# A change to a kernel

A Trainium2 kernel in Tile. Each change is traced through the code before it is run; then its result is given, and at the end why.

## The inputs

From the reference program:

~~~python
D_MODEL = 1024
BATCH = 1
SEQ = 256
DEPTH = 1
HEAD_DIM = 64
N_HEADS_DIL = 8
N_HEADS_RET = 8
W_DIL = N_HEADS_DIL * HEAD_DIM
W_RET = N_HEADS_RET * HEAD_DIM
MIX_WIDTH = W_DIL + W_RET
N_IN = 3 * W_DIL + 4 * W_RET
IN_SPLITS = (W_DIL, 2 * W_DIL, 3 * W_DIL, 3 * W_DIL + W_RET, 3 * W_DIL + 2 * W_RET, 3 * W_DIL + 3 * W_RET)
DILATED_PATTERNS = ((128, 1), (512, 4), (2048, 16))
BAND_BLOCK = 128
ROPE_THETA = 500000.0
ROT_DIM = HEAD_DIM // 4
RET_THETA = 10000.0
RET_CHUNK = 128
N_MEM = 256
N_HEADS_MEM = 4
MEM_HEAD_DIM = D_MODEL // N_HEADS_MEM
N_EXPERTS = 32
TOP_K = 4
D_FF_EXPERT = D_MODEL
SWIGLU_LIMIT = 7.0
SWIGLU_ALPHA = 1.702
MOE_BLOCK = 256
LN_EPS = 1e-5
DEEPNORM_ALPHA = (2 * DEPTH) ** 0.25
DEEPNORM_BETA = (8 * DEPTH) ** -0.25
kernel_name = "hybrid_dilated_retention_moe_block"
~~~

The reference program's inputs, by name, type and shape:

~~~text
x: float32 [1, 256, 1024]
mem: float32 [1, 256, 1024]
w_in: float32 [1, 1024, 3584]
ret_norm_g: float32 [1, 8, 64]
w_out: float32 [1, 1024, 1024]
ln1_g: float32 [1, 1024]
ln1_b: float32 [1, 1024]
mem_wq: float32 [1, 1024, 1024]
mem_wk: float32 [1, 1024, 1024]
mem_wv: float32 [1, 1024, 1024]
mem_wo: float32 [1, 1024, 1024]
ln2_g: float32 [1, 1024]
ln2_b: float32 [1, 1024]
router_w: float32 [1, 1024, 32]
router_b: float32 [1, 32]
w_gate: float32 [1, 32, 1024, 1024]
b_gate: float32 [1, 32, 1024]
w_up: float32 [1, 32, 1024, 1024]
b_up: float32 [1, 32, 1024]
w_down: float32 [1, 32, 1024, 1024]
b_down: float32 [1, 32, 1024]
ln3_g: float32 [1, 1024]
ln3_b: float32 [1, 1024]
~~~

## The kernel

This version passes the check below.

~~~python
from contextlib import ExitStack
import numpy as np
import concourse.bass as bass
import concourse.tile as tile
from concourse import mybir
from concourse.masks import make_identity
F32 = mybir.dt.float32
F32R = mybir.dt.float32r
BF16 = mybir.dt.bfloat16
I32 = mybir.dt.int32
U32 = mybir.dt.uint32
AF = mybir.ActivationFunctionType
ALU = mybir.AluOpType
AX = mybir.AxisListType
PSUM = bass.MemoryType.PSUM
P = 128
S = 256
D = 1024
NE = 32
NPAIR = NE // 2
CAP = 64
KC = D // P
N8 = 21
N4 = 7
AHEAD = 3
NLOOP = 4
SHIFT = 10000
WARM0 = 9
EPS = 1e-5
ALPHA = 2.0 ** 0.25
LIMIT = 7.0
SWI = 1.702
QA, KA, VA, QR, KR, VR, GR = range(7)
def host_consts():
    def rope(theta, half):
        inv = (1.0 / (np.float32(theta) ** (np.arange(half, dtype=np.float32) / np.float32(half)))).astype(np.float32)
        ang = np.arange(S, dtype=np.float32)[:, None] * inv[None, :]
        c, s = np.cos(ang).astype(np.float32), np.sin(ang).astype(np.float32)
        return np.concatenate([c, -s, s], axis=1)
    rot = np.concatenate([rope(500000.0, 8), rope(10000.0, 32)], axis=1)
    rot = rot.reshape(2, P, 120).transpose(1, 0, 2).reshape(P, 240)
    q = np.arange(P)[:, None]
    dist = P + q - np.arange(S)[None, :]
    n = (dist <= 128).astype(np.float64) + (dist % 4 == 0) + (dist % 16 == 0)
    n = np.where(dist >= 0, n, 0.0)
    mask = np.where(n > 0, np.log(np.maximum(n, 1.0)), -1e30)
    lg = np.log1p(-(2.0 ** (-5.0 - np.arange(8))))
    diff = np.arange(S)[None, :] - np.arange(P)[:, None]
    decay = np.where(diff[:, None, :] >= 0,
                     np.exp(lg[None, :, None] * np.maximum(diff, 0)[:, None, :]), 0.0) * 0.125
    up = (np.arange(P)[:, None] < np.arange(P)[None, :])
    return {
        "c_att": np.ascontiguousarray(np.concatenate([rot, mask], axis=1), dtype=np.float32),
        "c_decay": np.ascontiguousarray(decay, dtype=np.float32),
        "c_upper": np.ascontiguousarray(up, dtype=np.float32),
    }
def bcast_row(ap, n):
    return bass.AP(tensor=ap.tensor, offset=ap.offset, ap=[[0, P], [1, n]])
def hybrid_block(tc, I, out, dbg=None):
    with ExitStack() as ctx:
        _body(tc, tc.nc, ctx, I, out, dbg or {})
def _body(tc, nc, ctx, I, out, dbg):
    const = ctx.enter_context(tc.tile_pool(name="const", bufs=1))
    p8 = ctx.enter_context(tc.tile_pool(name="p8", bufs=N8))
    p4 = ctx.enter_context(tc.tile_pool(name="p4", bufs=N4))
    sm = ctx.enter_context(tc.tile_pool(name="sm", bufs=2))
    mm = ctx.enter_context(tc.tile_pool(name="mm", bufs=3, space=PSUM))
    tr = ctx.enter_context(tc.tile_pool(name="tr", bufs=2, space=PSUM))
    manual = ExitStack()
    manual.enter_context(tc.manual_schedule())
    live = [0]
    reserve = [0]
    def tile8(shape, dt=F32, weight=False):
        live[0] += 1
        assert live[0] <= N8, live
        if not weight and reserve[0]:
            reserve[0] -= 1
        return p8.tile([P] + shape, dt, name="t8", tag="t8")
    def free8(n=1, keep=0):
        live[0] -= n
        reserve[0] += keep
    def tile4(shape, dt=F32):
        return p4.tile([P] + shape, dt, name="t4", tag="t4")
    def mm_tile():
        return mm.tile([P, 1024], F32, name="mm", tag="mm")
    def tr_tile():
        return tr.tile([P, 512], F32, name="tr", tag="tr")
    def tr4():
        return tr_tile().rearrange("p (c s) -> p c s", c=4)
    def dump(name, ap):
        if name in dbg:
            nc.gpsimd.dma_start(out=dbg[name], in_=ap)
    def split(h, l, src):
        nc.scalar.copy(out=h, in_=src)
        nc.vector.tensor_sub(out=l, in0=src, in1=h.bitcast(F32))
    tok = [slice(0, P), slice(P, S)]
    half = [slice(0, 512), slice(512, 1024)]
    chunks = []
    def block_view(w, c0):
        return w.rearrange("(k p) d -> p k d", p=P)[:, :, c0:c0 + 512]
    def add_block(w, c0, halves=(0, 1)):
        for i in halves:
            chunks.append(block_view(w, c0)[:, 4 * i:4 * i + 4, :])
    w_in = I["w_in"][0]
    blocks = []
    for j in (QA, KA, QR, KR, VA, VR, GR):
        add_block(w_in, 512 * j)
    for i in range(2):
        for c in range(2):
            add_block(I["w_out"][0], 512 * c, (i,))
    add_block(I["mem_wk"][0], 0)
    add_block(I["mem_wk"][0], 512)
    add_block(I["mem_wq"][0], 0)
    add_block(I["mem_wq"][0], 512)
    add_block(I["mem_wv"][0], 0)
    add_block(I["mem_wv"][0], 512)
    for i in range(2):
        for c in range(2):
            add_block(I["mem_wo"][0], 512 * c, (i,))
    NPRE = len(chunks)
    def rows(n, e, kk):
        return I[n][0, e].rearrange("(k p) d -> p k d", p=P)[:, 2 * kk:2 * kk + 2, :]
    for pr in range(NPAIR):
        for n in ("w_gate", "w_up", "w_down"):
            for kk in range(4):
                for e in range(2):
                    chunks.append(rows(n, 2 * pr + e, kk))
    del chunks[-16:]
    def add_cols(n, c0, cn, *parts):
        for ks in parts:
            vs = [I[n][0, NE - 2 + e].rearrange("(k p) d -> p k d", p=P)[:, ks[0]:ks[-1], c0:c0 + cn] for e in range(2)]
            chunks.extend([(vs, [(a - ks[0], b - ks[0]) for a, b in zip(ks, ks[1:])]), None])
    for c in range(2):
        add_cols("w_up", 512 * c, 512, (0, 4), (4, 8))
    add_cols("w_down", 0, 512, (0, 4), (4, 6, 8))
    add_cols("w_down", 512, 256, (0, 4, 8))
    add_cols("w_down", 768, 256, (0, 4, 6, 8))
    wt = []
    def load_next():
        src = chunks[len(wt)]
        if isinstance(src, tuple):
            ts = [tile8(list(v.shape[1:]), weight=True) for v in src[0]]
            wt.extend(ts)
            for k0, k1 in src[1]:
                for t, v in zip(ts, src[0]):
                    nc.sync.dma_start(out=t[:, k0:k1, :], in_=v[:, k0:k1, :])
            return
        t = tile8(list(src.shape[1:]), weight=True)
        wt.append(t)
        nc.sync.dma_start(out=t, in_=src)
    def pump(upto=None):
        while len(wt) < len(chunks) and live[0] + reserve[0] + isinstance(chunks[len(wt)], tuple) < N8 and (upto is None or len(wt) < upto):
            load_next()
    nsplit = [0]
    ready = {}
    def do_split(weight=True):
        n = nsplit[0]
        nsplit[0] += 1
        c, j = divmod(n, 2)
        if c >= NPRE:
            return
        while len(wt) <= c:
            load_next()
        w = tile8([2, 2, 512], F32R, weight=weight)
        split(w[:, 0], w[:, 1], wt[c][:, 2 * j:2 * j + 2, :])
        if j == 1:
            free8()
        ready[n] = (w[:, 0], w[:, 1])
    used = [0]
    kept = [0]
    def step(keep=False):
        n = used[0]
        used[0] += 1
        if not keep:
            free8(kept[0])
            kept[0] = 0
        kept[0] += 1
        while nsplit[0] <= n + AHEAD:
            do_split(not keep)
        pump()
        return ready.pop(n)
    at = {}
    def when(n, *fs):
        at.setdefault(n, []).extend(fs)
    def run_at(n):
        for f in at.pop(n, ()):
            f()
    def mm3(ps, lh, ll, rh, rl, start, stop):
        nc.tensor.matmul(ps, lh, rh, start=start, stop=False)
        nc.tensor.matmul(ps, lh, rl, start=False, stop=False)
        nc.tensor.matmul(ps, ll, rh, start=False, stop=stop)
    def nat_step(ps, a, w, k0, ts=(0, 1)):
        for t in ts:
            for k in range(2):
                kk = k0 + k
                mm3(ps[:, t, :], a[0][:, kk, tok[t]], a[1][:, kk, tok[t]], w[0][:, k, :], w[1][:, k, :],
                    kk == 0, kk == KC - 1)
    def t_step(ps, a, w, k0):
        for k in range(2):
            kk = k0 + k
            for c in range(4):
                cs = slice(c * P, (c + 1) * P)
                mm3(ps[:, c, :], w[0][:, k, cs], w[1][:, k, cs], a[0][:, kk, :], a[1][:, kk, :],
                    kk == 0 and c % 2 == 0, kk == KC - 1 and c % 2 == 1)
    def block(kind, a):
        ps = mm_tile()
        ps = ps.rearrange("p (t d) -> p t d", t=2) if kind is nat_step else ps.rearrange("p (c s) -> p c s", c=4)
        for i in range(4):
            kind(ps, a, step(), 2 * i)
            run_at(used[0] - 1)
        return ps
    x_raw = tile8([KC, S])
    xs = (tile8([KC, S], F32R), tile8([KC, S], F32R))
    decay = tile8([8, S])
    att = tile4([1008])
    js = [slice(2 * j, 2 * j + 2) for j in range(4)]
    w_first = [tile8([4, 512], weight=True) for _ in range(2)]
    wt.extend(w_first)
    def load_x(k):
        nc.sync.dma_start(out=x_raw[:, k, :], in_=I["xT"][:, k, :])
    def load_w(c, k):
        nc.sync.dma_start(out=w_first[c][:, k, :], in_=chunks[c][:, k, :])
    def split_x(k, h=nc.scalar.copy):
        h(out=xs[0][:, k, :], in_=x_raw[:, k, :])
        nc.vector.tensor_sub(out=xs[1][:, k, :], in0=x_raw[:, k, :], in1=xs[0][:, k, :].bitcast(F32))
    for k in (slice(0, 1), slice(1, 2), js[1]):
        load_x(k)
        load_w(0, k)
    for j in range(2):
        load_x(js[2 + j])
        load_w(1, js[j])
    ones = const.tile([P, P], BF16, name="ones")
    nc.vector.memset(ones, 1.0)
    def warm(n):
        pt = tr4()
        for i in range(n):
            nc.tensor.matmul(pt, ones, ones[:, None, :].to_broadcast([P, 4, P]), start=(i == 0), stop=(i == n - 1))
    warm(WARM0)
    load_next()
    nc.sync.dma_start(out=att[:, 0:496], in_=I["c_att"])
    nc.sync.dma_start(out=att[:, 496:1008], in_=bcast_row(I["ret_norm_g"], 512))
    reserve[0] = 7
    pump()
    nc.sync.dma_start(out=decay, in_=I["c_decay"])
    rot = att[:, 0:240].rearrange("p (t d) -> p t d", t=2)
    mask = att[:, 240:496]
    retg = att[:, 496:1008]
    ident = const.tile([P, P], F32, name="ident")
    make_identity(nc, ident)
    half_neg = const.tile([P, 8], F32, name="half_neg")
    nc.gpsimd.memset(half_neg, -0.5)
    w = tile8([2, 2, 512], F32R, weight=True)
    for k in range(2):
        k1 = slice(k, k + 1)
        split_x(k1, nc.vector.tensor_copy)
        split(w[:, 0, k1], w[:, 1, k1], w_first[0][:, k1, :])
    ready[0] = (w[:, 0], w[:, 1])
    nsplit[0] = 1
    split_x(js[1])
    do_split()
    split_x(js[2])
    do_split()
    split_x(js[3])
    free8()
    def rsqrt_eps(o, var, n):
        nc.vector.tensor_scalar_add(out=o, in0=var, scalar1=EPS)
        nc.gpsimd.tensor_tensor(out=o, in0=o, in1=half_neg[:, :n], op=ALU.pow)
    T = {}
    def rotate(ps, dst, t, c0, hf, add):
        n = 2 * hf
        c = rot[:, t, c0:c0 + hf]
        s = rot[:, t, c0 + hf:c0 + 3 * hf]
        ab = tile4([2, 512])
        a = ab[:, 0, 0:8 * n].rearrange("p (h d) -> p h d", h=8)
        b = ab[:, 1, 0:8 * n].rearrange("p (h d) -> p h d", h=8)
        v = ps.rearrange("p (h d) -> p h d", d=64)
        o = dst.rearrange("p (h d) -> p h d", d=64)
        nc.vector.tensor_tensor(out=a.rearrange("p h (a d) -> p h a d", a=2),
                                in0=v[:, :, 0:n].rearrange("p h (a d) -> p h a d", a=2),
                                in1=c[:, None, None, :].to_broadcast([P, 8, 2, hf]), op=ALU.mult)
        nc.vector.tensor_tensor(out=b[:, :, 0:hf], in0=v[:, :, hf:n],
                                in1=s[:, None, 0:hf].to_broadcast([P, 8, hf]), op=ALU.mult)
        nc.vector.tensor_tensor(out=b[:, :, hf:n], in0=v[:, :, 0:hf],
                                in1=s[:, None, hf:n].to_broadcast([P, 8, hf]), op=ALU.mult)
        add.tensor_tensor(out=o[:, :, 0:n], in0=a, in1=b, op=ALU.add)
    def rotated(name, dil):
        ps = T.pop("ps")
        T[name] = tile4([2, 512])
        for t in range(2):
            if dil:
                nc.scalar.copy(out=T[name][:, t, :], in_=ps[:, t, :])
                rotate(ps[:, t, :], T[name][:, t, :], t, 0, 8, nc.vector)
            else:
                rotate(ps[:, t, :], T[name][:, t, :], t, 24, 32, nc.gpsimd)
    def to_t(name, o, i):
        if o not in T:
            T[o] = tile8([2, 4, S])
        for t in range(2):
            pt = tr4()
            for c in range(4):
                nc.tensor.transpose(pt[:, c, :], T[name][:, t, c * P:(c + 1) * P], ident)
            nc.scalar.copy(out=T[o][:, i, :, tok[t]], in_=pt)
    def dil_scores(t, g):
        nk = P * (t + 1)
        qk = T["qk_a"]
        ps = mm_tile()[:, 0:4 * nk].rearrange("p (h k) -> p h k", h=4)
        r = slice(g * 64, g * 64 + 64)
        for i in range(4):
            nc.tensor.matmul(ps[:, i, :], qk[r, 0, i, tok[t]], qk[r, 1, i, 0:nk],
                             start=(i % 2 == 0 if t else i == 0), stop=(i % 2 == 1 if t else i == 3))
        s = tile4([4, nk])
        st = sm.tile([P, 12], F32, name="st", tag="st", bufs=3)
        m = mask[:, S - nk:S]
        nc.vector.scalar_tensor_tensor(out=s, in0=ps, scalar=0.125, in1=m[:, None, :].to_broadcast([P, 4, nk]),
                                       op0=ALU.mult, op1=ALU.add)
        nc.vector.tensor_reduce(out=st[:, 0:4], in_=s, axis=AX.X, op=ALU.max, negate=True)
        T["s", t, g] = s, st
    def dil_exp(t, g):
        s, st = T["s", t, g]
        for i in range(4):
            nc.scalar.activation(out=s[:, i, :], in_=s[:, i, :], func=AF.Exp, bias=st[:, i:i + 1],
                                 accum_out=st[:, 4 + i:5 + i])
    def dil_norm(t, g):
        s, st = T["s", t, g]
        nc.vector.reciprocal(out=st[:, 8:12], in_=st[:, 4:8])
        nc.vector.tensor_tensor(out=s, in0=s, in1=st[:, 8:12].unsqueeze(2).to_broadcast([P, 4, P * (t + 1)]),
                                op=ALU.mult)
    def dil_t(t, g):
        if ("pT", g) not in T:
            T["pT", g] = tile8([4, 384])
        s, st = T["s", t, g]
        for kt in range(t + 1):
            pt = tr4()
            for i in range(4):
                nc.tensor.transpose(pt[:, i, :], s[:, i, kt * P:(kt + 1) * P], ident)
            c0 = (t if kt == 0 else 2) * P
            nc.scalar.copy(out=T["pT", g][:, :, c0:c0 + P], in_=pt)
    def ret_scores(g):
        sT = T["sT", g] = tile8([4, 384])
        qk = T["qk_r"]
        p0 = mm_tile().rearrange("p (h k) -> p h k", h=4)
        p1 = tr4()
        r = slice(g * 64, g * 64 + 64)
        for i in range(4):
            nc.tensor.matmul(p0[:, i, :], qk[r, 1, i, 0:P], qk[r, 0, i, :], start=(i % 2 == 0), stop=(i % 2 == 1))
        for i in range(4):
            nc.tensor.matmul(p1[:, i, :], qk[r, 1, i, P:S], qk[r, 0, i, P:S], start=(i == 0), stop=(i == 3))
        nc.vector.tensor_tensor(out=sT[:, :, 0:S], in0=p0, in1=decay[:, g::2, :], op=ALU.mult)
        nc.vector.tensor_tensor(out=sT[:, :, S:384], in0=p1, in1=decay[:, g::2, 0:P], op=ALU.mult)
    def values(i):
        if i == 0:
            T["v"] = tile8([2, 2, 512])
        nc.scalar.copy(out=T["v"][:, i], in_=T.pop("ps"))
    def dil_out(g):
        v = T["v"]
        po = mm_tile()[:, 0:512].rearrange("p (c s) -> p c s", c=2)
        for i in range(2):
            for e in range(2):
                hd = 4 * g + 2 * i + e
                r = slice(e * 64, e * 64 + 64)
                vs = slice(hd * 64, hd * 64 + 64)
                pT = T["pT", e]
                nc.tensor.matmul(po[r, i, :], v[:, 0, 0, vs], pT[:, hd // 2, 0:S], start=(i == 0), stop=False)
                nc.tensor.matmul(po[r, i, P:S], v[:, 0, 1, vs], pT[:, hd // 2, S:384],
                                 start=False, stop=(i == 1))
        if g == 0:
            T["mix"] = (tile8([KC, S], F32R), tile8([KC, S], F32R))
        mix = T["mix"]
        split(mix[0][:, 2 * g:2 * g + 2, :], mix[1][:, 2 * g:2 * g + 2, :], po)
    def ret_out(t):
        v = T["v"]
        pr = mm_tile()[:, 0:512]
        for hd in range(8):
            hs = slice(hd * 64, hd * 64 + 64)
            sg = T["sT", hd % 2][:, hd // 2]
            nc.tensor.matmul(pr[:, hs], sg[:, tok[t]], v[:, 1, 0, hs], start=(hd == 0), stop=(t == 0 and hd == 7))
            if t:
                nc.tensor.matmul(pr[:, hs], sg[:, S:384], v[:, 1, 1, hs], start=False, stop=(hd == 7))
        pr3 = pr.rearrange("p (h d) -> p h d", d=64)
        if t == 0:
            T["r1"] = tile4([2, 8, 64])
        r1 = T["r1"][:, t]
        st = sm.tile([P, 24], F32, name="rst", tag="rst")
        nc.vector.tensor_reduce(out=st[:, 0:8], in_=pr3, axis=AX.X, op=ALU.add)
        nc.vector.tensor_scalar_mul(out=st[:, 0:8], in0=st[:, 0:8], scalar1=1.0 / 64)
        nc.vector.tensor_tensor(out=r1, in0=pr3, in1=st[:, 0:8].unsqueeze(2).to_broadcast([P, 8, 64]),
                                op=ALU.subtract)
        T["r", t] = r1, st
    def ret_var(t):
        r1, st = T["r", t]
        r2 = tile4([8, 64])
        nc.scalar.activation(out=r2, in_=r1, func=AF.Square)
        nc.vector.tensor_reduce(out=st[:, 8:16], in_=r2, axis=AX.X, op=ALU.add)
        nc.vector.tensor_scalar_mul(out=st[:, 8:16], in0=st[:, 8:16], scalar1=1.0 / 64)
        rsqrt_eps(st[:, 16:24], st[:, 8:16], 8)
    def ret_scale(t):
        r1, st = T["r", t]
        nc.vector.tensor_tensor(out=r1, in0=r1, in1=st[:, 16:24].unsqueeze(2).to_broadcast([P, 8, 64]),
                                op=ALU.mult)
        r1f = r1.rearrange("p h d -> p (h d)")
        nc.gpsimd.tensor_tensor(out=r1f, in0=r1f, in1=retg, op=ALU.mult)
    def gates():
        gps = T.pop("ps")
        gr = T["gr"] = tile4([2, 512])
        nc.scalar.activation(out=gr, in_=gps, func=AF.Sigmoid)
        nc.vector.tensor_tensor(out=gr, in0=gr, in1=gps, op=ALU.mult)
    def ret_gate(t):
        r1f = T["r", t][0].rearrange("p h d -> p (h d)")
        nc.vector.tensor_tensor(out=r1f, in0=r1f, in1=T["gr"][:, t, :], op=ALU.mult)
    def ret_t(t):
        r1f = T["r", t][0].rearrange("p h d -> p (h d)")
        mix = T["mix"]
        pt = tr4()
        for c in range(4):
            nc.tensor.transpose(pt[:, c, :], r1f[:, c * P:(c + 1) * P], ident)
        split(mix[0][:, 4:8, tok[t]], mix[1][:, 4:8, tok[t]], pt)
    when(5, lambda: to_t("qa", "qk_a", 0))
    when(9, lambda: to_t("ka", "qk_a", 1))
    when(10, lambda: dil_scores(1, 0))
    when(11, lambda: dil_exp(1, 0), lambda: dil_scores(0, 0))
    when(12, lambda: dil_exp(0, 0), lambda: dil_norm(1, 0))
    when(13, lambda: to_t("qr", "qk_r", 0), lambda: dil_norm(0, 0))
    when(14, lambda: dil_t(1, 0), lambda: dil_scores(1, 1))
    when(15, lambda: dil_t(0, 0), lambda: dil_exp(1, 1))
    when(16, lambda: dil_scores(0, 1), lambda: dil_norm(1, 1))
    when(17, lambda: to_t("kr", "qk_r", 1), lambda: dil_exp(0, 1), lambda: free8())
    when(18, lambda: dil_norm(0, 1), lambda: ret_scores(0))
    when(19, lambda: dil_t(1, 1), lambda: ret_scores(1), lambda: free8(2, 2))
    when(20, lambda: dil_t(0, 1))
    when(22, lambda: dil_out(0))
    when(23, lambda: dil_out(1), lambda: free8(2))
    when(24, lambda: ret_out(0))
    when(25, lambda: ret_var(0), lambda: ret_out(1))
    when(26, lambda: ret_var(1), lambda: ret_scale(0), lambda: free8(3, 2))
    when(27, lambda: ret_scale(1))
    for name, f in (("qa", lambda: rotated("qa", True)), ("ka", lambda: rotated("ka", True)),
                    ("qr", lambda: rotated("qr", False)), ("kr", lambda: rotated("kr", False)),
                    ("va", lambda: values(0)), ("vr", lambda: values(1)), ("gr", gates)):
        T["ps"] = block(nat_step, xs)
        f()
    free8(2)
    mixs = T["mix"]
    x_nat = tile8([2, D])
    nc.sync.dma_start(out=x_nat, in_=I["x"].rearrange("(t p) d -> p t d", p=P))
    xn = [x_nat[:, t, :] for t in range(2)]
    m_raw = tile8([KC, S])
    nc.sync.dma_start(out=m_raw, in_=I["memT"])
    def ln_params(i):
        g, b = tile4([D]), tile4([D])
        for t, n in ((g, "g"), (b, "b")):
            nc.sync.dma_start(out=t, in_=bcast_row(I[f"ln{i}_{n}"], D))
        return g, b
    ms = (tile8([KC, S], F32R), tile8([KC, S], F32R))
    reserve[0] += 1
    def split_m(j):
        nc.scalar.copy(out=ms[0][:, js[j], :], in_=m_raw[:, js[j], :])
        nc.gpsimd.tensor_sub(out=ms[1][:, js[j], :], in0=m_raw[:, js[j], :], in1=ms[0][:, js[j], :].bitcast(F32))
    class Norm:
        def __init__(self, o, g, b):
            self.o, self.g, self.b = o, g, b
            self.bs = sm.tile([P, 2, 4, 6], F32, name="bs", tag="bs")
            self.mv = sm.tile([P, 2, 4], F32, name="mv", tag="mv")
        def take(self, t, c, ps):
            y = self.o[t][:, half[c]]
            nc.vector.scalar_tensor_tensor(out=y, in0=y, scalar=ALPHA, in1=ps,
                                           op0=ALU.mult, op1=ALU.add)
            nc.vector.bn_stats(out=self.bs[:, t, c, :], in_=y)
        def stats(self, t, cs):
            for q in range(cs.start // 256, cs.stop // 256):
                nc.vector.bn_stats(out=self.bs[:, t, q, :], in_=self.o[t][:, 256 * q:256 * q + 256])
        def rstd(self, t, n=2):
            mv = self.mv[:, t, :]
            nc.vector.bn_aggr(out=mv[:, 0:2], in_=self.bs[:, t, 0:n])
            rsqrt_eps(mv[:, 2:3], mv[:, 1:2], 1)
        def plain(self, t):
            mv = self.mv[:, t, :]
            nc.vector.tensor_scalar(out=mv[:, 3:4], in0=mv[:, 0:1], scalar1=mv[:, 2:3], scalar2=-1.0,
                                    op0=ALU.mult, op1=ALU.mult)
            for c in range(2):
                y = self.o[t][:, half[c]]
                nc.scalar.activation(out=y, in_=y, func=AF.Identity, scale=mv[:, 2:3], bias=mv[:, 3:4])
        def center(self, t):
            for c in range(2):
                y = self.o[t][:, half[c]]
                nc.vector.scalar_tensor_tensor(out=y, in0=y, scalar=self.mv[:, t, 0:1], in1=self.g[:, half[c]],
                                               op0=ALU.subtract, op1=ALU.mult)
        def scale(self, t, each=None):
            for c in range(2):
                y = self.o[t][:, half[c]]
                nc.vector.scalar_tensor_tensor(out=y, in0=y, scalar=self.mv[:, t, 2:3], in1=self.b[:, half[c]],
                                               op0=ALU.mult, op1=ALU.add)
                if each:
                    each(t, c)
        def finish(self, t, each=None):
            self.rstd(t, 4)
            self.center(t)
            self.scale(t, each)
    def pair_blocks(a, before_last):
        pss = [mm_tile().rearrange("p (t d) -> p t d", t=2) for _ in range(2)]
        for c in range(2):
            for i in range(2):
                nat_step(pss[c], a, step(), 2 * i)
                run_at(used[0] - 1)
        before_last()
        return pss
    for j in range(4):
        when(32 + j, lambda j=j: split_m(j))
    when(29, lambda: ret_gate(0), lambda: ret_gate(1))
    when(30, lambda: ret_t(0))
    when(31, lambda: ret_t(1))
    g1, b1 = ln_params(1)
    pss = pair_blocks(mixs, lambda: None)
    n1 = Norm(xn, g1, b1)
    for c in range(2):
        for i in range(2):
            nat_step(pss[c], mixs, step(), 4 + 2 * i)
            run_at(used[0] - 1)
        for t in range(2):
            n1.take(t, c, pss[c][:, t, :])
            if c:
                n1.rstd(t)
    dump("mixT", mixs[0].bitcast(F32))
    free8(3)
    x1s = (tile8([KC, S], F32R), tile8([KC, S], F32R))
    def x1_t(t):
        for j in range(2):
            pt = tr4()
            for c in range(4):
                nc.tensor.transpose(pt[:, c, :], xn[t][:, (4 * j + c) * P:(4 * j + c + 1) * P], ident)
            split(x1s[0][:, 4 * j:4 * j + 4, tok[t]], x1s[1][:, 4 * j:4 * j + 4, tok[t]], pt)
    kmT = tile8([KC, S])
    qmT = tile8([KC, S])
    reserve[0] = 1
    def ln1(t):
        n1.center(t)
        n1.scale(t)
    when(36, lambda: ln1(0))
    when(37, lambda: ln1(1))
    when(39, lambda: x1_t(0))
    when(41, lambda: x1_t(1))
    def keep_t(o, c):
        nc.scalar.copy(out=o[:, 4 * c:4 * c + 4, :], in_=T.pop("ps"))
    def mem_scores(g):
        ps = mm_tile().rearrange("p (t h m) -> p t h m", t=2, h=2)
        st = sm.tile([P, 12], F32, name="mst", tag="mst")
        for t in range(2):
            for h in range(2):
                for j in range(2):
                    dc = 4 * g + 2 * h + j
                    nc.tensor.matmul(ps[:, t, h, :], qmT[:, dc, tok[t]], kmT[:, dc, :],
                                     start=(h == 0 and j == 0), stop=(h == 1 and j == 1))
        nc.vector.tensor_reduce(out=st[:, 0:4], in_=ps.rearrange("p t h m -> p (t h) m"), axis=AX.X, op=ALU.max,
                                negate=True)
        nc.vector.tensor_scalar_mul(out=st[:, 0:4], in0=st[:, 0:4], scalar1=0.0625)
        T["ms", g] = ps, st
    def mem_exp(g):
        ps, st = T["ms", g]
        s = tile4([4, S])
        psv = ps.rearrange("p t h m -> p (t h) m")
        for i in range(4):
            nc.scalar.activation(out=s[:, i, :], in_=psv[:, i, :], func=AF.Exp, bias=st[:, i:i + 1],
                                 scale=0.0625, accum_out=st[:, 4 + i:5 + i])
        T["ms", g] = s, st
    def mem_norm(g):
        s, st = T["ms", g]
        nc.vector.reciprocal(out=st[:, 8:12], in_=st[:, 4:8])
        nc.vector.tensor_tensor(out=s, in0=s, in1=st[:, 8:12].unsqueeze(2).to_broadcast([P, 4, S]), op=ALU.mult)
    def mem_t(g):
        s = T["ms", g][0]
        pmT = T["pm", g] = tile4([2, 2, S])
        for t in range(2):
            pt = tr4()
            for h in range(2):
                for j in range(2):
                    nc.tensor.transpose(pt[:, 2 * h + j, :], s[:, 2 * t + h, j * P:(j + 1) * P], ident)
            nc.scalar.copy(out=pmT[:, :, :, tok[t]], in_=pt.rearrange("p (h j) s -> p h j s", h=2))
    def mem_out(g):
        if g == 0:
            T["c"] = (tile8([KC, S], F32R), tile8([KC, S], F32R))
        cs_, pmT = T["c"], T["pm", g]
        ps = mm_tile().rearrange("p (c s) -> p c s", c=4)
        for c in range(4):
            for j in range(2):
                nc.tensor.matmul(ps[:, c, :], vm[:, j, (4 * g + c) * P:(4 * g + c + 1) * P], pmT[:, c // 2, j, :],
                                 start=(c % 2 == 0 and j == 0), stop=(c % 2 == 1 and j == 1))
        split(cs_[0][:, 4 * g:4 * g + 4, :], cs_[1][:, 4 * g:4 * g + 4, :], ps)
    P2 = []
    when(51, lambda: P2.extend(ln_params(2)))
    when(49, lambda: mem_scores(0))
    when(50, lambda: mem_exp(0))
    when(51, lambda: mem_norm(0))
    when(53, lambda: mem_t(0), lambda: mem_scores(1))
    when(54, lambda: mem_exp(1), lambda: free8(2))
    when(55, lambda: mem_norm(1))
    when(57, lambda: mem_t(1))
    when(58, lambda: mem_out(0))
    for a, o in ((ms, kmT), (x1s, qmT)):
        for c in range(2):
            T["ps"] = block(t_step, a)
            keep_t(o, c)
    free8(2)
    vm = tile8([2, D])
    reserve[0] = 2
    for c in range(2):
        ps = block(nat_step, ms)
        nc.scalar.copy(out=vm[:, :, half[c]], in_=ps)
    free8(2)
    reserve[0] = 0
    rw = sm.tile([P, 2 * P], F32, name="oh", tag="oh", bufs=1).rearrange("p (k e) -> p k e", k=KC)
    nc.sync.dma_start(out=rw, in_=I["router_w"][0].rearrange("(k p) e -> p k e", p=P))
    rb = const.tile([P, NE], F32, name="rb")
    nc.sync.dma_start(out=rb, in_=bcast_row(I["router_b"], NE))
    gb = const.tile([P, 2, KC], F32, name="gb")
    nc.sync.dma_start(out=gb, in_=I["ln2_cols"])
    upper_f = tile4([P])
    nc.sync.dma_start(out=upper_f, in_=I["c_upper"])
    upper = const.tile([P, P], BF16, name="upper")
    nc.gpsimd.tensor_copy(out=upper, in_=upper_f)
    ones_f = const.tile([P, P], F32, name="ones_f")
    nc.gpsimd.memset(ones_f, 1.0)
    iota = const.tile([P, CAP], F32, name="iota")
    nc.gpsimd.iota(iota, pattern=[[1, CAP]], base=-SHIFT, channel_multiplier=0, allow_small_or_imprecise_dtypes=True)
    sel_id = const.tile([P, NE], F32, name="sel_id")
    for j in range(4):
        nc.gpsimd.tensor_copy(out=sel_id[32 * j:32 * j + 32, :], in_=ident[32 * j:32 * j + 32, 32 * j:32 * j + 32])
    rs = const.tile([P, 2, NE], F32, name="rs")
    cb = const.tile([P, NE], F32, name="cb")
    def router_sums():
        t = tile4([KC, NE])
        for j, o in ((1, t), (0, rw)):
            nc.gpsimd.tensor_tensor(out=o, in0=rw, in1=gb[:, j, :].unsqueeze(2).to_broadcast([P, KC, NE]), op=ALU.mult)
            nc.vector.tensor_reduce(out=rs[:, j, :], in_=o.rearrange("p k e -> p e k"), axis=AX.X, op=ALU.add)
    def router_const():
        pr = tr_tile()[:, 0:2 * NE]
        nc.tensor.matmul(pr, ones_f, rs.rearrange("p j e -> p (j e)"), start=True, stop=True)
        nc.vector.tensor_tensor(out=cb, in0=pr[:, NE:2 * NE], in1=rb, op=ALU.add)
        nc.vector.scalar_tensor_tensor(out=rw, in0=pr[:, None, 0:NE].to_broadcast([P, KC, NE]), scalar=-1.0 / D,
                                       in1=rw, op0=ALU.mult, op1=ALU.add)
    braw = tile4([D])
    for j, n in enumerate(("b_gate", "b_down", "b_up")):
        nc.sync.dma_start(out=braw[32 * j:32 * j + 32, :], in_=I[n][0])
    when(60, router_sums)
    when(62, router_const)
    when(61, lambda: mem_out(1), lambda: free8())
    pss = pair_blocks(T["c"], lambda: None)
    cs_ = T["c"]
    bias = tile4([D], F32R)
    g2, b2 = P2
    n2 = Norm(xn, g2, b2)
    lg = const.tile([P, 2, NE], F32, name="lg")
    v8 = const.tile([P, 2, 8], F32, name="v8")
    i8 = const.tile([P, 2, 8], U32, name="i8")
    f4 = const.tile([P, 2, 4], F32, name="f4")
    e4 = const.tile([P, 2, 4], F32, name="e4")
    se = const.tile([P, 4], F32, name="se")
    eq = tile4([2, 4, NE])
    G = const.tile([P, 2, NE], F32, name="G")
    selb = const.tile([P, 2, NE], BF16, name="selb")
    posm = const.tile([P, 2, NE], F32, name="posm")
    cnt = const.tile([P, NE], F32, name="cnt")
    def z_t(t, c):
        if c == 0:
            T["zt", t] = tile4([KC, P])
        pt = tr4()
        for i in range(4):
            nc.tensor.transpose(pt[:, i, :], xn[t][:, (4 * c + i) * P:(4 * c + i + 1) * P], ident)
        nc.scalar.copy(out=T["zt", t][:, 4 * c:4 * c + 4, :], in_=pt)
    def logits(t, c):
        if c == 0:
            T["pl", t] = mm_tile()[:, 0:NE]
        for k in range(4 * c, 4 * c + 4):
            nc.tensor.matmul(T["pl", t], T["zt", t][:, k, :], rw[:, k, :], start=(k == 0), stop=(k == KC - 1))
    def top(t):
        nc.vector.scalar_tensor_tensor(out=lg[:, t, :], in0=T["pl", t], scalar=n2.mv[:, t, 2:3], in1=cb,
                                       op0=ALU.mult, op1=ALU.add)
        nc.vector.max(out=v8[:, t, :], in_=lg[:, t, :])
        nc.vector.max_index(out=i8[:, t, :], in_max=v8[:, t, :], in_values=lg[:, t, :])
        nc.vector.tensor_scalar_add(out=f4[:, t, :], in0=i8[:, t, 0:4], scalar1=-float(SHIFT))
        nc.vector.tensor_tensor(out=eq[:, t], in0=iota[:, None, 0:NE].to_broadcast([P, 4, NE]),
                                in1=f4[:, t, :].unsqueeze(2).to_broadcast([P, 4, NE]), op=ALU.is_equal)
        with nc.allow_low_precision("0 or 1"):
            nc.vector.tensor_reduce(out=selb[:, t, :], in_=eq[:, t].rearrange("p j e -> p e j"), axis=AX.X, op=ALU.add)
    def bias_parts():
        for r in (0, 64):
            nc.scalar.copy(out=bias[r:r + 32, :], in_=braw[r:r + 32, :])
            nc.vector.tensor_sub(out=bias[r + 32:r + 64, :], in0=braw[r:r + 32, :], in1=bias[r:r + 32, :].bitcast(F32))
    ws = [[step(keep=c + i > 0) for i in range(2)] for c in range(2)]
    for c in range(2):
        for i in range(2):
            nat_step(pss[c], cs_, ws[c][i], 4 + 2 * i, (0,))
        n2.take(0, c, pss[c][:, 0, :])
        if c == 0:
            bias_parts()
    n2.rstd(0)
    for i in range(2):
        nat_step(pss[0], cs_, ws[0][i], 4 + 2 * i, (1,))
    n2.take(1, 0, pss[0][:, 1, :])
    for i in range(2):
        nat_step(pss[1], cs_, ws[1][i], 4 + 2 * i, (1,))
        z_t(0, i)
    z_t(1, 0)
    free8(2 + kept[0])
    pump()
    n2.take(1, 1, pss[1][:, 1, :])
    logits(0, 0)
    z_t(1, 1)
    logits(0, 1)
    n2.plain(0)
    logits(1, 0)
    logits(1, 1)
    n2.rstd(1)
    top(0)
    n2.plain(1)
    top(1)
    warm(7)
    pp = tr_tile()[:, 0:96].rearrange("p (a e) -> p a e", e=NE)
    nc.tensor.matmul(pp[:, 0, :], upper, selb[:, 0, :], start=True, stop=False)
    nc.tensor.matmul(pp[:, 1, :], ones, selb[:, 0, :], start=False, stop=False)
    nc.tensor.matmul(pp[:, 2, :], ones, selb[:, 0, :], start=False, stop=False)
    nc.tensor.matmul(pp[:, 1, :], upper, selb[:, 1, :], start=False, stop=False)
    nc.tensor.matmul(pp[:, 2, :], ones, selb[:, 1, :], start=False, stop=True)
    nc.vector.scalar_tensor_tensor(out=posm, in0=selb, scalar=-float(SHIFT), in1=pp[:, 0:2, :],
                                   op0=ALU.mult, op1=ALU.add)
    nc.scalar.copy(out=cnt, in_=pp[:, 2, :])
    warm(4)
    def weights():
        nc.vector.tensor_tensor(out=e4, in0=v8[:, :, 0:4], in1=v8[:, :, 0:1].to_broadcast([P, 2, 4]), op=ALU.subtract)
        nc.scalar.activation(out=e4, in_=e4, func=AF.Exp)
        nc.vector.tensor_reduce(out=se[:, 0:2], in_=e4, axis=AX.X, op=ALU.add)
        nc.vector.reciprocal(out=se[:, 2:4], in_=se[:, 0:2])
        nc.vector.tensor_tensor(out=e4, in0=e4, in1=se[:, 2:4].unsqueeze(2).to_broadcast([P, 2, 4]), op=ALU.mult)
        eqf = eq.rearrange("p t j e -> p (t j) e")
        nc.vector.tensor_tensor(out=eqf, in0=eqf, in1=e4.rearrange("p t j -> p (t j)").unsqueeze(2)
                                .to_broadcast([P, 8, NE]), op=ALU.mult)
        nc.vector.tensor_reduce(out=G, in_=eq.rearrange("p t j e -> p t e j"), axis=AX.X, op=ALU.add)
    def spread(a):
        return a.unsqueeze(3).to_broadcast([P, 2, 2, CAP])
    def masks(pos):
        oh = sm.tile([P, 2 * P], F32, name="oh", tag="oh", bufs=1).rearrange("p (t s) -> p t s", t=2)
        nc.vector.tensor_tensor(out=oh.rearrange("p t (e s) -> p t e s", e=2), in0=spread(pos),
                                in1=iota[:, None, None, :].to_broadcast([P, 2, 2, CAP]), op=ALU.is_equal)
        return oh
    def pick(selc):
        selt = sm.tile([P, 2, CAP], F32R, name="selt", tag="selt", bufs=1)
        nc.vector.tensor_copy(out=selt, in_=selc.unsqueeze(2).to_broadcast([P, 2, CAP]))
        return selt
    def gather(oh, xg=None):
        xg = tile4([KC, P]) if xg is None else xg
        for j in range(2):
            px = tr4()
            for c in range(4):
                ds_ = slice((4 * j + c) * P, (4 * j + c + 1) * P)
                for t in range(2):
                    nc.tensor.matmul(px[:, c, :], xn[t][:, ds_], oh[:, t, :], start=(c == 0 and t == 0),
                                     stop=(c == 3 and t == 1))
            for c in range(4):
                k = 4 * j + c
                nc.scalar.activation(out=xg[:, k, :], in_=px[:, c, :], func=AF.Identity, scale=gb[:, 0, k:k + 1],
                                     bias=gb[:, 1, k:k + 1])
        return xg
    def back(oh, gw):
        po = tr_tile()[:, 0:S]
        pw = tr_tile()[:, 0:2]
        for t in range(2):
            nc.tensor.transpose(po[:, tok[t]], oh[:, t, :], ident)
        for t in range(2):
            nc.tensor.matmul(pw, oh[:, t, :], gw[:, t, :], start=(t == 0), stop=(t == 1))
        ohT = sm.tile([P, S + 1], F32, name="ohT", tag="ohT", bufs=1)
        nc.scalar.copy(out=ohT[:, 0:S], in_=po)
        for e in range(2):
            r = slice(CAP * e, CAP * e + CAP)
            nc.scalar.copy(out=ohT[r, S:S + 1], in_=pw[r, e:e + 1])
        return ohT
    def scaled(o, ps, ohT):
        nc.scalar.activation(out=o, in_=ps, func=AF.Identity, scale=ohT[:, S:S + 1])
    def pair_mm(ps, lhs, w, kk, c, first, last):
        for k in range(2):
            for e in range(2):
                r = slice(64 * e, 64 * e + 64)
                nc.tensor.matmul(ps[r, half[c]], lhs[:, 2 * kk + k, r], w(e, k),
                                 start=(first and k == 0), stop=(last and k == 1))
    def biased(selt, j):
        ps = mm_tile()
        r = slice(64 * j, 64 * j + 64)
        sl = selt[r].rearrange("p e s -> p (e s)")
        for c in range(2):
            nc.tensor.matmul(ps[:, half[c]], sl, bias[r, half[c]], start=True, stop=False)
        return ps
    def ff(xg, selt, j, get, mid=None):
        ps = biased(selt, j)
        for kk in range(4):
            w = get()
            for c in range(2):
                pair_mm(ps, xg, lambda e, k: w[e][:, k, half[c]], kk, c, False, kk == 3)
            free8(2)
            if kk == 0 and mid:
                mid()
        return ps
    def gate(ps, g=None):
        g = tile4([D]) if g is None else g
        nc.vector.tensor_scalar_min(out=ps, in0=ps, scalar1=LIMIT)
        nc.scalar.activation(out=g, in_=ps, func=AF.Sigmoid, scale=SWI)
        nc.vector.tensor_tensor(out=g, in0=ps, in1=g, op=ALU.mult)
        return g
    def swiglu(ps, g, cs=(0, 1)):
        for c in cs:
            p = ps[:, half[c]]
            nc.vector.tensor_scalar(out=p, in0=p, scalar1=LIMIT, scalar2=-LIMIT, op0=ALU.min, op1=ALU.max)
            nc.vector.scalar_tensor_tensor(out=g[:, half[c]], in0=p, scalar=1.0, in1=g[:, half[c]],
                                           op0=ALU.add, op1=ALU.mult)
        return g
    def h_t(u, hT=None, cs=(0, 1)):
        hT = tile4([KC, P]) if hT is None else hT
        for j in cs:
            ph = tr4()
            for c in range(4):
                nc.tensor.transpose(ph[:, c, :], u[:, (4 * j + c) * P:(4 * j + c + 1) * P], ident)
            nc.scalar.copy(out=hT[:, 4 * j:4 * j + 4, :], in_=ph)
        return hT
    def down(hT, get, ohT, o=None, mid=None):
        ps = mm_tile()
        for kk in range(4):
            w = get()
            for c in range(2):
                pair_mm(ps, hT, lambda e, k: w[e][:, k, half[c]], kk, c, kk == 0, kk == 3)
            free8(2)
            if kk == 1 and mid:
                mid()
        o = tile4([D]) if o is None else o
        scaled(o, ps, ohT)
        return o
    def scatter(o, ohT, cs=half, after=None):
        for c in cs:
            for t in range(2):
                py = tr_tile()[:, 0:c.stop - c.start]
                nc.tensor.matmul(py, ohT[:, tok[t]], o[:, c], start=True, stop=True)
                nc.vector.tensor_tensor(out=y[t][:, c], in0=y[t][:, c], in1=py, op=ALU.add)
                if after:
                    after(t, c)
    wpos = [NPRE]
    def stream_get():
        pump()
        n = wpos[0]
        wpos[0] += 2
        while len(wt) < n + 2:
            load_next()
        return wt[n], wt[n + 1]
    def static_masks(pr):
        return masks(posm[:, :, 2 * pr:2 * pr + 2])
    def static_pick(pr):
        return pick(sel_id[:, 2 * pr:2 * pr + 2])
    def static_back(oh, pr):
        return back(oh, G[:, :, 2 * pr:2 * pr + 2])
    y = []
    def init_y():
        y.extend(tile4([D]) for t in range(2))
        for t in range(2):
            nc.vector.tensor_tensor(out=y[t], in0=xn[t], in1=g2, op=ALU.mult)
            nc.vector.tensor_tensor(out=y[t], in0=y[t], in1=b2, op=ALU.add)
    def add_bias():
        gt = tile4([S])
        for t in range(2):
            pg = tr_tile()
            nc.tensor.transpose(pg[0:NE, 0:P], G[:, t, :], ident)
            nc.scalar.copy(out=gt[32:64, tok[t]], in_=pg[0:NE, 0:P])
        for t in range(2):
            for c in range(2):
                pb = tr_tile()
                nc.tensor.matmul(pb, gt[32:64, tok[t]], braw[32:64, half[c]], start=True, stop=True)
                nc.vector.scalar_tensor_tensor(out=y[t][:, half[c]], in0=y[t][:, half[c]], scalar=ALPHA, in1=pb,
                                               op0=ALU.mult, op1=ALU.add)
    ni = const.tile([P, 4], F32, name="ni")
    ni32 = const.tile([P, 1], I32, name="ni32")
    back_by = const.tile([P, 3 * NPAIR], F32, name="back_by")
    def tables():
        nc.vector.tensor_reduce(out=ni[:, 0:1], in_=cnt, axis=AX.X, op=ALU.max)
        for r in range(1, 4):
            nc.vector.tensor_scalar(out=ni[:, r:r + 1], in0=ni[:, 0:1], scalar1=float(CAP * r) + 0.5,
                                    scalar2=float(NPAIR), op0=ALU.is_gt, op1=ALU.mult)
        nc.vector.tensor_reduce(out=ni[:, 0:1], in_=ni[:, 1:4], axis=AX.X, op=ALU.add)
        nc.vector.tensor_copy(out=ni32, in_=ni[:, 0:1])
        for r in range(3):
            nc.gpsimd.memset(back_by[:, NPAIR * r:NPAIR * r + NPAIR], -float(CAP * (r + 1)))
    def extra():
        with tc.For_i(0, n_extra, 1) as i:
            pr = i % NPAIR
            pst = const.tile([P, 2, 2], F32, name="pst")
            gst = const.tile([P, 2, 2], F32, name="gst")
            sst = const.tile([P, 2], F32, name="sst")
            by = const.tile([P, 1], F32, name="by")
            nc.vector.tensor_copy(out=by, in_=back_by[:, bass.ds(i, 1)])
            nc.vector.tensor_scalar_add(out=pst, in0=posm[:, :, bass.ds(pr * 2, 2)], scalar1=by)
            nc.vector.tensor_copy(out=gst, in_=G[:, :, bass.ds(pr * 2, 2)])
            nc.vector.tensor_copy(out=sst, in_=sel_id[:, bass.ds(pr * 2, 2)])
            ta, tb = [tile8([D], weight=True) for _ in range(2)]
            ws = [tile8([2, D], weight=True) for _ in range(NLOOP)]
            as_t = lambda a: a.rearrange("p (k s) -> p k s", k=KC)
            oh = masks(pst)
            selt = pick(sst)
            xg = gather(oh, as_t(ta))
            ohT = back(oh, gst)
            count = [0]
            def getter(n):
                def get():
                    kk, j = count[0] % 4, 2 * (count[0] % (NLOOP // 2))
                    count[0] += 1
                    for e in range(2):
                        src = I[n][0, bass.ds(pr * 2 + e, 1)].rearrange("o k d -> (o k) d")
                        nc.sync.dma_start(out=ws[j + e], in_=src.rearrange("(k p) d -> p k d", p=P)
                                          [:, 2 * kk:2 * kk + 2, :])
                    return ws[j:j + 2]
                return get
            g = gate(ff(xg, selt, 0, getter("w_gate")), tb)
            u = swiglu(ff(xg, selt, 1, getter("w_up")), g)
            scatter(down(h_t(u, as_t(ta)), getter("w_down"), ohT, tb), ohT, after=n3.stats)
    LN3 = {}
    def load_rows():
        LN3["rows"] = tile4([D])
        for j, n in enumerate("gb"):
            nc.sync.dma_start(out=LN3["rows"][32 * j:32 * j + 1, :], in_=I[f"ln3_{n}"])
        reserve[0] = 1
    def spread_rows():
        LN3["gb"] = tile8([2, D])
        for j in range(2):
            for c in range(2):
                pt = tr_tile()
                r = slice(32 * j, 32 * j + 1)
                nc.tensor.matmul(pt, ones_f[r, :], LN3["rows"][r, half[c]], start=True, stop=True)
                nc.scalar.copy(out=LN3["gb"][:, j, half[c]], in_=pt)
    prev = None
    oh = static_masks(0)
    selt = static_pick(0)
    xg = gather(oh)
    for pr in range(NPAIR - 1):
        if pr == NPAIR - 4:
            load_rows()
        ps = ff(xg, selt, 0, stream_get, (lambda: scatter(*prev)) if pr else None)
        if pr == 0:
            weights()
            init_y()
        g = gate(ps)
        ohT = static_back(oh, pr)
        oh = static_masks(pr + 1)
        u = swiglu(ff(xg, selt, 1, stream_get), g)
        xg, selt = gather(oh), static_pick(pr + 1)
        prev = (down(h_t(u), stream_get, ohT, mid={0: add_bias, NPAIR - 3: spread_rows}.get(pr)), ohT)
        if pr == 0:
            tables()
    n_extra = nc.values_load(ni32[0:1, 0:1], min_val=0, max_val=3 * NPAIR)
    g = gate(ff(xg, selt, 0, stream_get, lambda: scatter(*prev)))
    def cols_mm(ps, lhs, w, k0, j0):
        for k in range(4):
            for e in range(2):
                r = slice(64 * e, 64 * e + 64)
                nc.tensor.matmul(ps[r, :], lhs[:, k0 + k, r], w[e][:, j0 + k, :],
                                 start=(k0 + k == 0 and lhs is not xg), stop=(k0 + k == KC - 1))
    ohT = static_back(oh, NPAIR - 1)
    ps = biased(selt, 1)
    hT = tile4([KC, P])
    for c in range(2):
        for i in range(2):
            cols_mm(ps[:, half[c]], xg, stream_get(), 4 * i, 0)
            free8(2)
            if (c, i) == (1, 0):
                h_t(g, hT, (0,))
        swiglu(ps, g, (c,))
    h_t(g, hT, (1,))
    n3 = Norm(y, LN3["gb"][:, 0, :], LN3["gb"][:, 1, :])
    o = tile4([D])
    o_v = out.rearrange("(t p) d -> p t d", p=P)
    for c0, n in ((0, 512), (512, 256), (768, 256)):
        cs = slice(c0, c0 + n)
        ps = mm_tile()[:, 0:n]
        for k0 in range(0, KC, 4):
            if k0 == 0 or n == 512:
                w = stream_get()
                free8(2)
            cols_mm(ps, hT, w, k0, k0 % (2048 // n))
        scaled(o[:, cs], ps, ohT)
        scatter(o, ohT, (cs,), n3.stats)
    manual.close()
    extra()
    for t in range(2):
        n3.finish(t, each=lambda t, c: (nc.sync, nc.scalar)[c].dma_start(out=o_v[:, t, half[c]],
                                                                         in_=y[t][:, half[c]]))
_INS = ["x", "xT", "memT", "w_in", "ret_norm_g", "w_out", "ln1_g", "ln1_b", "mem_wq", "mem_wk", "mem_wv", "mem_wo",
        "ln2_g", "ln2_b", "router_w", "router_b", "w_gate", "b_gate", "w_up", "b_up", "w_down", "b_down",
        "ln3_g", "ln3_b"]
def host_layout(inputs):
    a = {n: np.ascontiguousarray(np.asarray(inputs[n])) for n in inputs if n not in ("x", "mem")}
    x = np.asarray(inputs["x"])[0]
    mem = np.asarray(inputs["mem"])[0]
    a["x"] = np.ascontiguousarray(x)
    a["xT"] = np.ascontiguousarray(x.T.reshape(KC, P, S).transpose(1, 0, 2))
    a["memT"] = np.ascontiguousarray(mem.T.reshape(KC, P, S).transpose(1, 0, 2))
    a["ln2_cols"] = np.ascontiguousarray(
        np.stack([np.asarray(inputs[n]).reshape(KC, P).T for n in ("ln2_g", "ln2_b")], axis=1))
    a.update(host_consts())
    return a
def kernel(**inputs):
    import concourse.bacc as _bacc
    from concourse.bass_utils import run_bass_kernel_spmd as _run
    a = host_layout(inputs)
    nc = _bacc.Bacc("TRN2", target_bir_lowering=False, num_devices=1)
    arrays, aps = {}, {}
    for n in sorted(a):
        arrays[f"in_{n}_dram"] = a[n]
        aps[n] = nc.dram_tensor(f"in_{n}_dram", a[n].shape, mybir.dt.from_np(a[n].dtype), kind="ExternalInput").ap()
    o = nc.dram_tensor("out_0_dram", (1, S, D), F32, kind="ExternalOutput").ap()
    with tile.TileContext(nc) as tc:
        hybrid_block(tc, aps, o[0])
    r = _run(nc, [arrays], core_ids=[0])
    return r.results[0]["out_0_dram"]
~~~

## The check

Each version is built for the chip and then run in the instruction-level simulator with its race detector on. The run must end, and the outputs must be finite and agree with the reference within bounds. A version can fail by a data race, a semaphore race, a deadlock, NaN or inf, wrong values, a read of memory that it has not written, or a refusal by the build. The simulator fills memory that was never written with NaN and refuses most reads of bytes that still belong to an earlier tile. Tile gives a tile its slot at its first write; tiles of one tag take their slots in the order in which the code first writes them, while other ready work may be reordered; a deadlock over slots is found when the kernel is built. The race detector takes semaphore waits and drains, with what follows from them, as order. Queue order serves between TensorE's matmuls and transposes, except in the row-tile case below; on another engine it does not order a compute instruction's write after an earlier compute instruction's read, whatever the distance. It also counts as data races, when nothing orders them, two engines on one PSUM bank and 32-partition quadrant, reads included; two matmuls from different row tiles of one tiling mode into one bank and quadrant; and two Pool instructions in which different Q7 cores both read or both write the same 16 partitions, the cores being counted from each operand's start partition. A wait on an engine's compute instruction covers its earlier compute instructions. Most reads of SBUF or PSUM bytes last written under another tensor's name are refused, padding included.

## Change 1, to the kernel above

~~~diff
--- before.py
+++ after.py
@@ -20,8 +20,8 @@
 NPAIR = NE // 2
 CAP = 64
 KC = D // P
-N8 = 21
-N4 = 7
+N8 = 22
+N4 = 6
 AHEAD = 3
 NLOOP = 4
 SHIFT = 10000
@@ -623,7 +623,7 @@
     sel_id = const.tile([P, NE], F32, name="sel_id")
     for j in range(4):
         nc.gpsimd.tensor_copy(out=sel_id[32 * j:32 * j + 32, :], in_=ident[32 * j:32 * j + 32, 32 * j:32 * j + 32])
-    rs = const.tile([P, 2, NE], F32, name="rs")
+    rs = sm.tile([P, S + 1], F32, name="ohT", tag="ohT", bufs=1)[:, 0:2 * NE].rearrange("p (j e) -> p j e", j=2)
     cb = const.tile([P, NE], F32, name="cb")
     def router_sums():
         t = tile4([KC, NE])
@@ -637,8 +637,8 @@
         nc.vector.scalar_tensor_tensor(out=rw, in0=pr[:, None, 0:NE].to_broadcast([P, KC, NE]), scalar=-1.0 / D,
                                        in1=rw, op0=ALU.mult, op1=ALU.add)
     braw = tile4([D])
-    for j, n in enumerate(("b_gate", "b_down", "b_up")):
-        nc.sync.dma_start(out=braw[32 * j:32 * j + 32, :], in_=I[n][0])
+    for j, n in enumerate(("b_gate", "b_up")):
+        nc.sync.dma_start(out=braw[64 * j:64 * j + 32, :], in_=I[n][0])
     when(60, router_sums)
     when(62, router_const)
     when(61, lambda: mem_out(1), lambda: free8())
@@ -653,7 +653,7 @@
     f4 = const.tile([P, 2, 4], F32, name="f4")
     e4 = const.tile([P, 2, 4], F32, name="e4")
     se = const.tile([P, 4], F32, name="se")
-    eq = tile4([2, 4, NE])
+    eqs = []
     G = const.tile([P, 2, NE], F32, name="G")
     selb = const.tile([P, 2, NE], BF16, name="selb")
     posm = const.tile([P, 2, NE], F32, name="posm")
@@ -671,6 +671,9 @@
         for k in range(4 * c, 4 * c + 4):
             nc.tensor.matmul(T["pl", t], T["zt", t][:, k, :], rw[:, k, :], start=(k == 0), stop=(k == KC - 1))
     def top(t):
+        if t == 0:
+            eqs.append(tile4([2, 4, NE]))
+        eq = eqs[0]
         nc.vector.scalar_tensor_tensor(out=lg[:, t, :], in0=T["pl", t], scalar=n2.mv[:, t, 2:3], in1=cb,
                                        op0=ALU.mult, op1=ALU.add)
         nc.vector.max(out=v8[:, t, :], in_=lg[:, t, :])
@@ -724,6 +727,7 @@
     nc.scalar.copy(out=cnt, in_=pp[:, 2, :])
     warm(4)
     def weights():
+        eq = eqs[0]
         nc.vector.tensor_tensor(out=e4, in0=v8[:, :, 0:4], in1=v8[:, :, 0:1].to_broadcast([P, 2, 4]), op=ALU.subtract)
         nc.scalar.activation(out=e4, in_=e4, func=AF.Exp)
         nc.vector.tensor_reduce(out=se[:, 0:2], in_=e4, axis=AX.X, op=ALU.add)
@@ -853,20 +857,23 @@
         return back(oh, G[:, :, 2 * pr:2 * pr + 2])
     y = []
     def init_y():
-        y.extend(tile4([D]) for t in range(2))
+        y.extend((tile4([D]), g2))
         for t in range(2):
             nc.vector.tensor_tensor(out=y[t], in0=xn[t], in1=g2, op=ALU.mult)
+        for t in range(2):
             nc.vector.tensor_tensor(out=y[t], in0=y[t], in1=b2, op=ALU.add)
     def add_bias():
         gt = tile4([S])
+        bd = tile4([D])
+        nc.scalar.dma_start(out=bd[0:NE, :], in_=I["b_down"][0])
         for t in range(2):
             pg = tr_tile()
             nc.tensor.transpose(pg[0:NE, 0:P], G[:, t, :], ident)
-            nc.scalar.copy(out=gt[32:64, tok[t]], in_=pg[0:NE, 0:P])
+            nc.scalar.copy(out=gt[0:NE, tok[t]], in_=pg[0:NE, 0:P])
         for t in range(2):
             for c in range(2):
                 pb = tr_tile()
-                nc.tensor.matmul(pb, gt[32:64, tok[t]], braw[32:64, half[c]], start=True, stop=True)
+                nc.tensor.matmul(pb, gt[0:NE, tok[t]], bd[0:NE, half[c]], start=True, stop=True)
                 nc.vector.scalar_tensor_tensor(out=y[t][:, half[c]], in0=y[t][:, half[c]], scalar=ALPHA, in1=pb,
                                                op0=ALU.mult, op1=ALU.add)
     ni = const.tile([P, 4], F32, name="ni")
@@ -915,23 +922,23 @@
             scatter(down(h_t(u, as_t(ta)), getter("w_down"), ohT, tb), ohT, after=n3.stats)
     LN3 = {}
     def load_rows():
-        LN3["rows"] = tile4([D])
+        gb3 = LN3["gb"] = tile8([2, D])
         for j, n in enumerate("gb"):
-            nc.sync.dma_start(out=LN3["rows"][32 * j:32 * j + 1, :], in_=I[f"ln3_{n}"])
-        reserve[0] = 1
+            nc.sync.dma_start(out=gb3[0:1, j, :], in_=I[f"ln3_{n}"])
     def spread_rows():
-        LN3["gb"] = tile8([2, D])
+        gb3 = LN3["gb"]
         for j in range(2):
             for c in range(2):
                 pt = tr_tile()
-                r = slice(32 * j, 32 * j + 1)
-                nc.tensor.matmul(pt, ones_f[r, :], LN3["rows"][r, half[c]], start=True, stop=True)
-                nc.scalar.copy(out=LN3["gb"][:, j, half[c]], in_=pt)
+                nc.tensor.matmul(pt, ones_f[0:1, :], gb3[0:1, j, half[c]], start=True, stop=True)
+                nc.scalar.copy(out=gb3[:, j, half[c]], in_=pt)
     prev = None
     oh = static_masks(0)
     selt = static_pick(0)
     xg = gather(oh)
     for pr in range(NPAIR - 1):
+        if pr == NPAIR - 5:
+            reserve[0] = 1
         if pr == NPAIR - 4:
             load_rows()
         ps = ff(xg, selt, 0, stream_get, (lambda: scatter(*prev)) if pr else None)
~~~

### Trace

1. The diff, in order.
 - `N8` 21 to 22 and `N4` 7 to 6 change the slots of tags `t8` (8192 B each) and `t4` (4096 B each).
 - `rs` leaves `const` and becomes a view of a tile of `sm` tag `ohT`, `bufs=1`.
 - `braw` loses `b_down`. `b_gate` goes to rows 0-31 and `b_up` to rows 64-95.
 - `eq` is now made in `top(0)` and fetched from `eqs` in `weights`.
 - `init_y` makes one new tile and reuses `g2` as `y[1]`, with its loop split in two.
 - `add_bias` takes `gt` on rows 0-31 and a new `t4` tile `bd`, loaded on the ScalarE queue.
 - `load_rows` and `spread_rows` use one `t8` tile, `gb3`, in place of `rows`. `reserve[0] = 1` moves to pair 11.

2. Does it fit? The pools `p8` and `p4` take 22*8192 + 6*4096 = 204800 B.
 - `const`, rounded to 32 B per tile: 256+512+32+128+64+256+512+256+128+128 = 2272 through `cb`. `lg` to `cnt` add 1248, `ni`, `ni32` and `back_by` add 256, and the four loop tiles add 128. That makes 3904.
 - `sm`: st 192, rst 192, bs 384, mv 64, mst 128, oh 1024, selt 512, ohT 1056, together 3552.
 - The total is 212256 B. The Trainium skill's SBUF page gives about 208 KiB usable, so a few hundred bytes remain.

3. Who writes `rs` before it is read? `router_sums` at step 60 reduces into `rs[:, j, :]` for j=1 and 0, covering all 64 columns. `router_const` at step 62 reads exactly those. The next `ohT` tile is first written in `back`, after that matmul in the code, so the single slot comes free. `back` then writes columns 0-255, and column 256 on both row halves. Nothing of `rs` is read under the new name.

4. Do the missing `braw` rows matter? `bias_parts` reads `braw[r:r+32]` for r in 0 and 64 only, and both are loaded. Rows 32-63 have no remaining reader, since `add_bias` now reads `bd[0:NE]`. The last use of `braw` is therefore in `bias_parts`.

5. Is the aliasing of `g2` sound? The first loop computes `y[0] = xn[0]*g2`, then `y[1] = xn[1]*g2` in place. `g2` is not needed afterwards: `gather` takes its scale from `gb`, and `n2` only calls `take`, `rstd` and `plain`, none of which reads `g`. The values agree with the earlier version.

6. Is `gb3` sound? The DMAs fill row 0 of both halves. Each matmul reads `gb3[0:1, j, half[c]]` and the following copy overwrites the same columns on all partitions from the matmul's result, so it cannot overtake that read. K=1 with both operands at partition 0 is legal. The `t8` count: pair 10 ends with at most 20 live. With `reserve` 1, `pump` stops at 21 in pair 11. Its last `free8(2)` leaves at most 19, and `gb3` makes 20. The assertion `live[0] <= N8` holds, and the tile exists before the `spread_rows` call of pair 13.

7. Are six `t4` slots enough in the attention phase? Lifetimes are counted from first write to last access, in code order. After step 11 the live tiles are `att`, two score tiles, `qr` and one `ab`: 5. After step 15: `att`, s(1,1), `kr`, `ab`: 4. Around step 28: r1, gr, g1, b1: 4. At step 57: g2, b2, pm0, s1 and pm1: 5. At step 60: g2, b2, pm1, braw and t: 5.

8. Router phase: at `z_t(1, 0)` the live tiles are g2, b2, bias, zt0 and zt1: 5. `eq` is first written after `logits(1, 1)`, giving g2, b2, bias, eq: 4. `gather(oh)` makes 5. After `weights()` frees eq, `init_y` has g2, b2, bias, xg, y0: 5. Then b2 is dead.

9. Pair 0 from there: bias, y0, g2 (as y[1]) and xg are 4, and `gate` adds g: 5. The second `ff` ends the old xg, and `gather(oh)` writes the next: bias, y0, g2, g, xg' is 5. `h_t(u)` writes hT: 6, exactly `N4`. After its transposes g is dead, leaving bias, y0, g2, xg', hT: 5.

10. Then `down` calls `mid()` at `kk == 1`, which for pair 0 is `add_bias`. Its writes come in this order: the DMA into `bd` takes the sixth slot, and `nc.scalar.copy(out=gt[0:NE, tok[t]], ...)` is the first write of `gt`. Who can give up a seventh slot?
 - bias is read by the next pair's `biased`.
 - y0 and g2 are accumulators to the end.
 - xg' is read by the next `ff`.
 - bd is read by the `pb` matmuls, which also need gt.
 - hT is read by `pair_mm` at kk 2 and 3.
 Only hT could come free, and its last readers stand behind the `pb` matmuls on TensorE.

11. The cycle is: the gt copy waits for hT's release, that waits for the kk 2 and 3 matmuls, those follow the `pb` matmul in TensorE order, and it waits for gt. The old constant checks this count. There bias, braw, y0, y1, xg', hT and gt made exactly 7. Replacing braw by bd removes nothing at this moment, while `N4` dropped by one.

12. Could reordering dissolve it? If ready work may pass, the kk 2 and 3 matmuls need neither gt nor bd, could be issued first and would free hT. The region lies inside `tc.manual_schedule()`, closed only by `manual.close()` near the end. Its definition is not printed. Its name and the kernel's hand-placed `warm` calls point to kept code order, under which the cycle stands.

13. The remaining pairs: bias, y0, y1, g, xg', hT is 6. `spread_rows` adds no `t4` tile now, and `o` follows hT's end or replaces g. At the tail, hT is written after g: bias, y0, y1, xg, g, hT is 6, and `o` follows g and xg. `extra` creates no `t4` tile, and its six `t8` tiles fit.

14. Weighing: space, aliasing, values and operand rules close. The one finding is seven simultaneous `t4` tiles against six slots in pair 0's `add_bias`. The forecast is a slot deadlock found at build, with some doubt left because reordering could free hT.

Verdict before the run: it deadlocks (chance of passing: 25 in 100).

### Result

The version deadlocked.

~~~text
DeadlockException: Deadlock detected!
Tile t4_2332 (needed by I-2337, InstTensorCopy from kernel.py::872) is waiting for a slot of tag 't4' (without tag= or offset=, a tile's tag is its name) of pool 'p4' (bufs=6); all of that tag's slots are held by t4_1603, t4_1921, t4_2189, t4_2265, t4_2294, t4_2333.
Tile t8_2365 (needed by I-2366, InstDMACopy from kernel.py::150) is waiting for a slot of tag 't8' (without tag= or offset=, a tile's tag is its name) of pool 'p8' (bufs=22); all of that tag's slots are held by t8_2030, t8_2146, t8_2148, t8_2158, t8_2160, t8_2170, t8_2172, t8_2213, t8_2215, t8_2225, t8_2227, t8_2237, t8_2239, t8_2249, t8_2251, t8_2308, t8_2310, t8_2320, t8_2322, t8_2353, t8_2355, t8_915.
If the tiles on a line above must be live at the same time, raise bufs= for their tag or give some of them another tag.
  line 1017, in kernel: with tile.TileContext(nc) as tc:
~~~

## Trying a fix

Steps 10 and 11 found this fault: `t4_2332` is `gt`, needed by the copy I-2337, while `t4_2333`, likely `bd`, and five others hold all six slots. A repair can house `gt` outside `t4`; `t8` has room because `free8(2)` precedes `mid()`.

~~~diff
--- before.py
+++ after.py
@@ -864,5 +864,5 @@
             nc.vector.tensor_tensor(out=y[t], in0=y[t], in1=b2, op=ALU.add)
     def add_bias():
-        gt = tile4([S])
+        gt = tile8([S])
         bd = tile4([D])
         nc.scalar.dma_start(out=bd[0:NE, :], in_=I["b_down"][0])
@@ -877,4 +877,5 @@
                 nc.vector.scalar_tensor_tensor(out=y[t][:, half[c]], in0=y[t][:, half[c]], scalar=ALPHA, in1=pb,
                                                op0=ALU.mult, op1=ALU.add)
+        free8()
     ni = const.tile([P, 4], F32, name="ni")
     ni32 = const.tile([P, 1], I32, name="ni32")
~~~

`add_bias` then peaks at six `t4` tiles. At `kk == 1` at most 20 `t8` tiles count as live, so `gt` makes 21, and its slot comes from matmuls already issued. `free8()` returns the count; the next weight load may wait for the `pb` matmuls, which do not need that load. SBUF use is unchanged. What remains is a fault later in the kernel that the deadlock hid, such as the `gb3` or `g2` reuse. Chance of passing: 86 in 100.

The patched version passed the check.

The run confirms that moving `gt` alone ends the slot deadlock, and that no fault hidden behind it fails the check; the patched version was not run on a chip. The patch cures the fault: `N8 = 22` and `N4 = 6` stay. It gives up one `t8` slot for prefetched weights while `add_bias` runs in pair 0. `gt` was not the only tile that a repair could move: `bd`, which fits a `t8` tile too, could have moved in its place. That variant was not run.

## Why change 1 failed

The deciding rule comes from the check's text: a tile takes its slot at its first write. The slot returns only after the tile's last access, so when no other slot of the tag can come free, a last reader queued behind the waiting write closes a cycle. Before the change `N4 = 7` met the peak in `add_bias` exactly, with `braw` serving both biases and `b_down`.

On a chip. The build stops while the instructions are being ordered, so no program exists and nothing reaches a chip.

The trace in hindsight. The forecast of the trace was right. Steps 9 to 11 decided it, and they hold: they put the peak in pair 0's `add_bias` and the release of `hT` behind the `pb` matmuls. The space total of step 2 recounts to 212256 B with a few hundred bytes left, and the counts of steps 6 to 8 and 13 hold too. Step 12 left open whether reordering could help, since the definition of `tc.manual_schedule()` is not printed; the result settles that the kk 2 and 3 matmuls were not moved ahead to free `hT`. The trace named no second fault, and the patched version showed none.

To carry over. When a change lowers `bufs` of a shared tag, adds a tile to it or lengthens the life of one, count the live tiles at every point in code order, including inside callbacks such as `mid`. At the peak, check whether the only tile that could free a slot has its last readers behind the instruction that waits.
